# A change to a kernel

A Trainium2 kernel in raw Bass. Each change is traced through the code before it is run; then its result is given, and at the end why.

## The inputs

From the reference program:

~~~python
D_MODEL = 1024
BATCH = 1
SEQ = 512
DEPTH = 1
CHUNK = 64
N_LEFT_CHUNKS = 8
BAND = (N_LEFT_CHUNKS + 1) * CHUNK
HEAD_DIM = 64
N_HEADS_A = 8
N_HEADS_B = 8
WIDTH_A = N_HEADS_A * HEAD_DIM
WIDTH_B = N_HEADS_B * HEAD_DIM
POOL_WINDOWS = (2, 4, 8, 16)
N_POOL_GROUPS = len(POOL_WINDOWS)
POOL_GROUP_DIM = D_MODEL // 8
WIDTH_C = N_POOL_GROUPS * POOL_GROUP_DIM
N_BRANCHES = 3
MAX_REL_DIST = 2 * CHUNK
REL_TABLE = MAX_REL_DIST + CHUNK
D_FF = 2816
CONV_WIDTH = 3
Q_BLOCK = 128
EPS = 1e-6
IN_SIZES = (WIDTH_A, WIDTH_A, WIDTH_A, WIDTH_B, WIDTH_B, WIDTH_B, WIDTH_C,
            N_BRANCHES * D_MODEL)
IN_COLS = sum(IN_SIZES)
IN_SPLITS = [int(v) for v in np.cumsum(IN_SIZES)[:-1]]
kernel_name = "hybrid_chunk_causal_gated_branches"
_drawn_inputs = setup_inputs
def setup_inputs(seed: int = 0) -> dict:
    key = jax.random.key(seed)
    ks = jax.random.split(key, 20)
    f32 = jnp.float32
    n = lambda k, shape, s: jax.random.normal(k, shape, f32) * s
    L = DEPTH
    return {
        "x": n(ks[0], (BATCH, SEQ, D_MODEL), 1.0),
        "norm_mix": 1.0 + n(ks[1], (L, D_MODEL), 0.05),
        "w_in": n(ks[2], (L, D_MODEL, IN_COLS), D_MODEL ** -0.5),
        "b_gate": n(ks[3], (L, N_BRANCHES * D_MODEL), 0.1),
        "q_norm_a": 1.0 + n(ks[4], (L, HEAD_DIM), 0.05),
        "k_norm_a": 1.0 + n(ks[5], (L, HEAD_DIM), 0.05),
        "rel_bias_a": n(ks[6], (L, N_HEADS_A, REL_TABLE), 0.5),
        "w_pool": n(ks[7], (L, N_POOL_GROUPS, POOL_GROUP_DIM, POOL_GROUP_DIM), POOL_GROUP_DIM ** -0.5),
        "pool_scale": 1.0 + n(ks[8], (L, WIDTH_C), 0.1),
        "w_branch_a": n(ks[9], (L, WIDTH_A, D_MODEL), WIDTH_A ** -0.5),
        "w_branch_b": n(ks[10], (L, WIDTH_B, D_MODEL), WIDTH_B ** -0.5),
        "w_branch_c": n(ks[11], (L, WIDTH_C, D_MODEL), WIDTH_C ** -0.5),
        "w_out": n(ks[12], (L, D_MODEL, D_MODEL), D_MODEL ** -0.5),
        "norm_ffn": 1.0 + n(ks[13], (L, D_MODEL), 0.05),
        "w_up": n(ks[14], (L, D_MODEL, 2 * D_FF), D_MODEL ** -0.5),
        "conv_w": n(ks[15], (L, CONV_WIDTH, 2 * D_FF), CONV_WIDTH ** -0.5),
        "conv_b": n(ks[16], (L, 2 * D_FF), 0.02),
        "w_down": n(ks[17], (L, D_FF, D_MODEL), D_FF ** -0.5),
    }
def setup_inputs(seed=0):
    import zlib
    import numpy as np
    out = dict(_drawn_inputs(seed))
    spreads = {}
    factors = {'q_norm_a': 8.0, 'k_norm_a': 8.0, 'conv_b': 4.229}
    for name, (base, spread) in spreads.items():
        noise = np.random.default_rng([zlib.crc32(name.encode()), seed]).standard_normal(out[name].shape)
        drawn = base * np.exp(spread * noise) if base else spread * noise
        out[name] = __import__('jax').numpy.asarray(drawn.astype(out[name].dtype))
    for name, factor in factors.items():
        out[name] = (out[name] * factor).astype(out[name].dtype)
    return out
~~~

## The kernel

This version passes the check below. Parts that the changes do not touch are left out, as marked.

~~~python
import concourse.bass as bass
from concourse import mybir
from contextlib import ExitStack
FP32 = mybir.dt.float32
F32R = mybir.dt.float32r
ACT = mybir.ActivationFunctionType
ALU = mybir.AluOpType
P = 128
S = 512
TT = S // P
D = 1024
KD = D // P
HD = 64
PAIRS = 4
WB = 512
# ... lines 16 to 21 left out
MASKED = -1e30
WINDOWS = (2, 4, 8, 16)
GROUPS = (3, 2, 1, 0)
UNIT = KD * P
Q_A, K_A, V_A, Q_B, K_B, V_B, U_C, GATE = 0, 4, 8, 12, 16, 20, 24, 28
N_VA = 0
N_VB0 = 4
N_QK0 = 5
N_VB = 6
# ... lines 31 to 38 left out
T_OFF = (0, 512, 1024, 896)
SCORES = 1280
PROJ = (0, 1)
# ... lines 42 to 53 stand in the diff
    with ctx:
        def sb(name, shape, dt=FP32):
            return ctx.enter_context(nc.sbuf_tensor(name, shape, dt))
        def sem(name):
            return ctx.enter_context(nc.semaphore(name))
# ... lines 59 to 63 left out
        w_raw = sb("w_raw", [P, 2, UNIT])
        w_hi = sb("w_hi", [P, 2, UNIT], F32R)
        w_lo = sb("w_lo", [P, 2, UNIT], F32R)
        h_hi = sb("h_hi", [P, KD, S], F32R)
        h_lo = sb("h_lo", [P, KD, S], F32R)
        ident = sb("ident", [P, P])
        ones_heads = sb("ones_heads", [P, P], F32R)
        ones_all = sb("ones_all", [P, P], F32R)
        g_row = sb("g_row", [KD, P])
        g_mix = sb("g_mix", [P, KD])
# ... lines 74 to 76 left out
        tok = sb("tok", [P, 6, TT])
# ... lines 78 to 89 left out
        xt_hi, xt_lo = region(0, ("xt_hi", [P, KD, S], F32R), ("xt_lo", [P, KD, S], F32R))
        d_r_hi, d_r_lo, h_sum, squares, r_mix = region(
            38, ("d_r_hi", [P, TT, P], F32R), ("d_r_lo", [P, TT, P], F32R), ("h_sum", [P, KD, S], FP32),
            ("squares", [P, D], FP32), ("r_mix", [P, S], FP32))
        x_in, = region(64, ("x_in", [P, TT, D], FP32))
# ... lines 95 to 97 left out
        (v_a, v_b, bias_rev, pa1, qk_hi, qk_lo, pt_hi, pt_lo, v_st, pa0, qk_raw, sq, rn, nt, o_other, o_sum) = region(
            64, ("v_a", [P, TT, WB], FP32), ("v_b", [P, TT, WB], FP32), ("bias_rev", [P, 2, S], FP32),
            ("pa1", [P, 3 * P * 8], FP32),
            ("qk_hi", [P, 2, S], F32R), ("qk_lo", [P, 2, S], F32R),
            ("pt_hi", [P, SCORES], F32R), ("pt_lo", [P, SCORES], F32R),
            ("v_st", [P, 2, TT, P], F32R),
# ... lines 104 to 130 left out
        sq_x1, r_hi, r_lo = region(132, ("sq_x1", [P, D], FP32), ("r_hi", [P, TT, P], F32R), ("r_lo", [P, TT, P], F32R))
        a_hi, a_lo = region(124, ("a_hi", [P, 2, UNIT], F32R), ("a_lo", [P, 2, UNIT], F32R))
        out_sb, = region(92, ("out_sb", [P, 8, S], FP32))
        ps = ctx.enter_context(nc.psum_tensor("ps", [P, 8, S], FP32))
        sums_dram = nc.dram_tensor("down_sums", (NP, P, 4 * WB), FP32, kind="Internal").ap()
        frow_dram = nc.dram_tensor("rel_bias_rows", (8, REL_ROW), FP32, kind="Internal").ap()
        x_landed = [sem(f"x_landed{t}") for t in range(TT)]
        gmix_landed, gmix_in_psum, gmix_ready = sem("gmix_landed"), sem("gmix_in_psum"), sem("gmix_ready")
# ... lines 139 to 142 left out
        w_landed = [sem("w_landed0"), sem("w_landed1")]
        hi_ready, lo_ready, unit_done = sem("hi_ready"), sem("lo_ready"), sem("unit_done")
        const_step, const_ready, rows_zero = sem("const_step"), sem("const_ready"), sem("rows_zero")
# ... lines 146 to 151 stand in the diff
                                                          sem("h_lo_ready"))
        frow_step, frow_ready, bias_ready = sem("frow_step"), sem("frow_ready"), sem("bias_ready")
        v_b_half = sem("v_b_half")
        v_stored, v_b_stored = sem("v_stored"), sem("v_b_stored")
# ... lines 156 to 158 left out
        heads_step = sem("heads_step")
# ... lines 160 to 191 left out
        a_hi_ready, a_lo_ready = sem("a_hi_ready"), sem("a_lo_ready")
        p_done, c_ready, u_step, u_ready, out22_ready = (sem("p_done"), sem("c_ready"), sem("u_step"), sem("u_ready"),
                                                        sem("out22_ready"))
# ... lines 195 to 202 stand in the diff
            return slice(HD * h, HD * h + HD)
        def segs():
            return [(qt, S_OFF[qt], P * (qt + 1)) for qt in (3, 2, 1, 0)]
        def seg2(qt):
            return S_OFF[qt] + (0, 1, 2, 3)[(3, 2, 0, 1).index(qt)]
# ... lines 208 to 213 stand in the diff
        wu_v = w_up[0].rearrange("(k p) (j c) -> p k j c", p=P, c=P)
        wd_v = w_down[0].rearrange("(q k p) (h c) -> p q k h c", k=2, p=P, h=2)
        sums_v = sums_dram.rearrange("q p (j c) -> p q j c", c=WB)
        act_pairs = act_sb[:, :, :].rearrange("p (q k) c -> p q (k c)", k=2)
        d_raw = [w_raw[:, :, :], w_raw2[:, :, :]]
        d_whi = [w_hi[:, :, :], h_hi[:, 0:4, :].rearrange("p (u k) c -> p u (k c)", u=2)]
        d_wlo = [w_lo[:, :, :], h_lo[:, 0:4, :].rearrange("p (u k) c -> p u (k c)", u=2)]
        out_v = out[0].rearrange("(t p) (h d) -> p t h d", p=P, h=2)
        @block.sync
        def _(sp):
            def x_load(t):
                sp.dma_start(x_in[:, t, :], xw[:, t, :]).then_inc(x_landed[t], 16)
            def load(n, slot, halves):
                if not (isinstance(n, int) and n < 2):
                    sp.wait_ge(lo_ready, n - 1)
                for i, src in enumerate(halves):
                    k, c = src.shape[1], src.shape[-1]
                    dst = w_raw[:, slot, i * k * c:(i + 1) * k * c].rearrange("p (k c) -> p k c", k=k)
                    sp.dma_start(dst, src).then_inc(w_landed[slot], 16)
            def cols(n, slot, view, j):
                load(n, slot, [view[:, 0:4, j, :], view[:, 4:8, j, :]])
# ... lines 235 to 241 stand in the diff
            values(N_VA + 2, 2, V_A * P)
            sp.wait_ge(rows_zero, 1)
            for src, (t, c), n in ((conv_w[0, 0], CW0, 44), (conv_w[0, 1], CW1, 44), (b_gate[0], BG, 24),
                                   (norm_ffn[0], GF, 8), (conv_w[0, 2], CW2, 44),
                                   (conv_b[0], CB, 44), (pool_scale[0], PSC, 4)):
                sp.dma_start(rows[c:c + n, t, :], src.rearrange("(r c) -> r c", c=P)).then_inc(rows_landed, 16)
            for src, (t, c) in ((q_norm_a, GQ), (k_norm_a, GK)):
                for i in range(2):
                    sp.dma_start(rows[c:c + 1, t, i * HD:(i + 1) * HD], src[:, :]).then_inc(rows_landed, 16)
            sp.dma_start(frow[:, 1, 0:REL], rel_bias_a[0]).then_inc(rel_landed, 16)
            values(N_VA + 3, 3, V_A * P)
            values(N_VB0, 0, V_B * P)
# ... lines 254 to 272 left out
            sp.wait_ge(negmax_ready, 8 * TT)
            sp.dma_start(wp_raw[:, :, :], w_pool[0].rearrange("g c e -> c g e")).then_inc(wp_landed, 16)
# ... lines 275 to 283 left out
            sp.wait_ge(pl_ready, 4)
            sp.dma_start(x_re[:, :, :], xw).then_inc(xre_landed, 16)
# ... lines 286 to 288 left out
            def sums_store(p):
                sp.wait_ge(t_ready, p + 1)
# ... lines 291 to 297 left out
            sp.wait_ge(unit_done, N_OUT)
# ... lines 299 to 317 left out
            def down_load(m, e, u, first, halves):
                if first and e == 0:
                    sp.wait_ge(lo_ready, N_DOWN - 1 + u)
                elif not first:
                    sp.wait_ge(d_lo, m - 3)
                for i, (dst, src) in enumerate(halves):
                    sp.dma_start(dst, src).then_inc(d_landed[2 * e + u], 16)
            def unit_half(e, u, i):
                return d_raw[e][:, u:u + 1, i * WB:i * WB + WB]
            def load_x(step, e, first=False):
                sp.wait_ge(t_stored, step * 16 + 16)
# ... lines 329 to 347 left out
            sp.wait_ge(out22_ready, 1)
            sp.dma_start(out_v[:, 2:4, 1, :], out_sb[:, 5:8:2, :]).then_inc(out_stored, 16)
            for i, b8 in enumerate((0, 2, 1, 3, 4)):
                sp.wait_ge(out_ready, i + 1)
                sp.dma_start(out_v[:, b8 // 2, b8 % 2, :], out_sb[:, b8, :]).then_inc(out_stored, 16)
            sp.wait_ge(out_ready, 6)
            sp.dma_start(out_v[:, 3, 0, 0:HT], out_sb[:, 6, 0:HT]).then_inc(out_stored, 16)
            sp.wait_ge(out_stored, 8 * 16)
        @block.gpsimd
        def _(pool):
            pool.memset(rows[:, :, :], 0.0).then_inc(rows_zero, 1)
            pool.memset(ident[:, :], 0.0).then_inc(const_step, 1)
# ... lines 360 to 407 left out
            with pool.Fori(0, KF // 2) as jj:
                for i in range(2):
                    j = jj * 2 + i
                    pool.wait_ge(sg_ready, j + 1)
                    pool.tensor_tensor(sg[:, i, :], sg[:, i, :], conv_out[:, 2 * i, :], ALU.mult).then_inc(silu_ready, 1)
                    pool.wait_ge(silu_ready, j + 1)
                    pool.wait_ge(conv_done, j * 2 + 2)
                    pool.tensor_tensor(act_sb[:, j, :],
                                       sg[:, i, :], conv_out[:, 2 * i + 1, :], ALU.mult).then_inc(act_ready, 1)
        @block.scalar
        def _(act_e):
            a = act_e
            act = nc.scalar.activation
            def hi(n, slot):
                a.wait_ge(w_landed[slot], ((n // 2 + 1) * 32) if isinstance(n, int) else 0)
                if not (isinstance(n, int) and n < 2):
                    a.wait_ge(unit_done, n - 1)
                act(w_hi[:, slot, :], w_raw[:, slot, :], ACT.Copy).then_inc(hi_ready, 1)
            def hi_at(n, slot, half):
                a.wait_ge(w_landed[slot], half * 32 + 32)
                a.wait_ge(unit_done, n - 1)
                act(w_hi[:, slot, :], w_raw[:, slot, :], ACT.Copy).then_inc(hi_ready, 1)
# ... lines 430 to 463 stand in the diff
            act(tok[:, 3, :], tok[:, 2, :], ACT.Exp, scale=-0.5).then_inc(exp0_done, 1)
            values_hi(N_VA + 3, 3)
            values_hi(N_VB0, 0)
            a.wait_ge(r_mix_in_psum, 1)
            act(r_mix[:, :], ps[:, R_BANK, :], ACT.Copy).then_inc(r_mix_ready, 1)
            def h_split_hi(k):
                a.wait_ge(h_sum_ready, k + 2)
                act(h_hi[:, k:k + 2, :], h_sum[:, k:k + 2, :], ACT.Copy).then_inc(h_hi_ready, 2)
# ... lines 472 to 474 left out
            for t in range(TT):
                last = act(v_a[:, t, :], ps[:, V_A_BANKS[t], :], ACT.Copy, scale=tok[:, 5, t:t + 1])
            last.then_inc(v_stored, 1)
# ... lines 478 to 481 left out
            def proj_a(t, i, bank, used, prev):
# ... lines 483 to 487 left out
                act(qk_raw[:, i, :], ps[:, bank, :], ACT.Copy).then_inc(proj_raw, 1)
            def norms_a(pair, bank=SS_BANK):
                a.wait_ge(ss_done, pair * 2 + 2)
                act(rn[:, :, :], ps[:, bank:bank + 2, :], ACT.Ln, scale=1.0 / HD, bias=eps[:, :]).then_inc(lnq_done, 1)
                a.wait_ge(lnq_done, pair + 1)
                act(rn[:, :, :], rn[:, :, :], ACT.Exp, scale=-0.5).then_inc(expq_done, 1)
            def hat_hi(t, i):
                a.wait_ge(hat_ready, t + 1)
                act(qk_hi[:, i, :], qk_raw[:, i, :], ACT.Copy).then_inc(qk_hi_ready, 1)
            hi(N_QK0 + 1, 0)
            proj_a(0, 0, QK0_BANK, N_QK0 + 1, False)
# ... lines 499 to 516 stand in the diff
                    for i, (qt, c, n) in enumerate(segs()):
                        a.wait_ge(negmax_ready, hh * 4 + (i + 1))
                        act(pa[h][:, c:c + n], pa[h][:, c:c + n], ACT.Exp, scale=-1.0, bias=hstat[:, h, 0, qt:qt + 1],
                            accum_out=hstat[:, h, 1, qt:qt + 1]).then_inc(exp_done, 1)
                else:
# ... lines 522 to 524 left out
                    act(keep[h][:, :], flat, ACT.Sigmoid, scale=-0.125).then_inc(keep_done, 1)
                    act(pa[h][:, 0:SCORES], flat, ACT.Sigmoid, scale=0.125).then_inc(beta_done, 1)
            def v_split_hi(s, v, pair):
                if not (isinstance(s, int) and s == 0):
                    a.wait_ge(pv_done, s * 2)
                for h in range(2):
                    last = act(v_st[:, h, :, own(h)], v[:, :, bass.ds(pair * P + h * HD, HD)], ACT.Copy)
                last.then_inc(v_hi_ready, 1)
            def pt_split_hi(s, h, first):
# ... lines 534 to 537 left out
                act(pt_hi[:, :], flat, ACT.Copy).then_inc(pt_hi_ready, 1)
            def o_part(s, h):
# ... lines 540 to 542 left out
                act(o_other[own(1 - h), :], ps[own(1 - h), HEAD[h], :], ACT.Copy).then_inc(o_part_ready, 1)
            def o_split_hi(s):
                a.wait_ge(o_sum_ready, s * 2 + 2)
                act(o_hi[:, s, :], o_sum[:, :], ACT.Copy).then_inc(o_hi_ready, 1)
# ... lines 547 to 550 left out
            def slot_a(s, proj):
# ... lines 552 to 560 left out
                else:
                    a.wait_ge(unit_done, b + 1)
                    act(qk_hi[:, 0, :], ps[:, PROJ[0], :], ACT.Copy).then_inc(qk_hi_ready, 1)
# ... lines 564 to 566 left out
                else:
                    a.wait_ge(unit_done, b + 2)
                    act(qk_hi[:, 1, :], ps[:, PROJ[1], :], ACT.Copy).then_inc(qk_hi_ready, 1)
# ... lines 570 to 587 left out
            def slot_b(s):
# ... lines 589 to 593 left out
                act(qk_hi[:, 0, :], ps[:, PROJ[0], :], ACT.Copy).then_inc(qk_hi_ready, 1)
# ... lines 595 to 597 left out
                act(qk_hi[:, 1, :], ps[:, PROJ[1], :], ACT.Copy).then_inc(qk_hi_ready, 1)
# ... lines 599 to 619 left out
            def u_store(i, bank):
# ... lines 621 to 623 left out
                act(u_pad[:, GROUPS[i], 16:16 + S], ps[:, bank, :], ACT.Copy).then_inc(u_stored, 1)
# ... lines 625 to 632 left out
            act(wp_hi[:, :, :], wp_raw[:, :, :], ACT.Copy).then_inc(wp_hi_ready, 1)
            def pl_hi_split(i):
# ... lines 635 to 637 left out
                act(pl_hi[:, i % 2, :], pl[:, :], ACT.Copy).then_inc(pl_hi_ready, 1)
            def oc_split_hi(i):
                a.wait_ge(mix_done, i + 1)
                g = GROUPS[i]
                act(oc_hi[:, g, :], ps[:, MIX + i, :], ACT.Copy, scale=pcol(PSC, g)).then_inc(oc_hi_ready, 1)
# ... lines 643 to 661 left out
            with a.Fori(0, KD // 2) as mm:
                for i in range(2):
# ... lines 664 to 676 left out
                    act(m_hi[:, m, :], mg[:, 0, :], ACT.Copy).then_inc(m_hi_ready, 1)
            a.preload_act_table_set("natural_log_exp_and_others")
            def x1_square(t):
                a.wait_ge(x1_ready, t + 1 if t < TT - 1 else TT + 1)
                act(sq_x1[:, :], x1[:, t, :], ACT.Square, accum_out=tok[:, 0, t:t + 1]).then_inc(x1_ssq, 1)
# ... lines 682 to 688 left out
            for k in range(KD):
                a.wait_ge(x1_t_done, k + 1)
                act(h_hi[:, k, :], ps[:, k, :], ACT.Copy, scale=pcol(GF, k)).then_inc(h2_hi, 1)
            x1_square(2)
            x1_square(3)
            act(tok[:, 2, :], tok[:, 0, :], ACT.Ln, scale=1.0 / D, bias=eps[:, :]).then_inc(x1_ln, 1)
            a.wait_ge(x1_ln, 1)
            act(tok[:, 3, :], tok[:, 2, :], ACT.Exp, scale=-0.5).then_inc(x1_exp, 1)
# ... lines 697 to 699 left out
            act(r_ffn[:, :], ps[:, 4, :], ACT.Copy).then_inc(r_ready, 1)
# ... lines 701 to 719 left out
            def down_hi(m, e, u, use, wide=UNIT):
# ... lines 721 to 725 left out
                act(d_whi[e][:, u, 0:wide], d_raw[e][:, u, 0:wide], ACT.Copy).then_inc(d_hi, 1)
            def a_hi_x(step, e):
# ... lines 728 to 730 left out
                act(a_hi[:, e, 0:S], act_sb[:, step * 2, :], ACT.Copy).then_inc(a_hi_ready, 1)
                act(a_hi[:, e, S:UNIT], s13[:, e, :], ACT.Copy).then_inc(a_hi_ready, 1)
            def a_hi_y(p, e):
                a.wait_ge(s4_ready, p + 1)
                a.wait_ge(d_done, p * 2 + (2 * NP - 2))
                act(a_hi[:, e, 0:3 * HT], act_pairs[:, p, HT:4 * HT], ACT.Copy).then_inc(a_hi_ready, 2)
# ... lines 737 to 760 left out
            act(c1[:, :, :], ps[:, 4:6, :], ACT.Copy).then_inc(c_ready, 1)
            a.wait_ge(d_done, 2 * NP - 1)
            act(c5[:, :, :], ps[:, 6:8, :], ACT.Copy).then_inc(c_ready, 1)
            down_hi(2 * NP + 2, 0, 0, 6)
            a.wait_ge(p_done, 2)
            act(c6[:, :, :], ps[:, 0:2, :], ACT.Copy).then_inc(c_ready, 1)
            a_hi_y(1, 0)
            down_hi(2 * NP + 3, 0, 1, 6, WB)
            with a.Fori(0, 4) as kk:
                prepare_y(kk * 2 + 2, 1, kk + 6)
                prepare_y(kk * 2 + 3, 0, kk + 7)
# ... lines 772 to 775 left out
        def _(d):
            v = nc.vector
            def lo(n, slot):
                d.wait_ge(hi_ready, n + 1)
                v.tensor_tensor(w_lo[:, slot, :], w_raw[:, slot, :], r32(w_hi[:, slot, :]), ALU.subtract)\
                    .then_inc(lo_ready, 1)
            v.memset(r32(ones_heads[:, :]), 0.0).then_inc(heads_step, 1)
            d.wait_ge(heads_step, 1)
            v.memset(r32(ones_heads[0:HD, 0:HD]), 1.0)
# ... lines 785 to 794 stand in the diff
                    c = slice(i * WB, i * WB + WB)
                    last = v.scalar_tensor_tensor(out=w_lo[:, u % 2, c], in0=w_raw[:, u % 2, c],
                                                  scalar=g_mix[:, 2 * u + i:2 * u + i + 1], in1=r32(w_hi[:, u % 2, c]),
                                                  op0=ALU.mult, op1=ALU.subtract)
                last.then_inc(lo_ready, 1)
            def parts_added(k):
# ... lines 801 to 814 stand in the diff
            v.tensor_scalar(ms, tok[:, 0, :], -0.5 / D, -0.5 * EPS, ALU.mult, ALU.add).then_inc(tok_step, 1)
            d.wait_ge(exp0_done, 1)
            d.wait_ge(tok_step, 1)
            v.tensor_tensor(c, r, r, ALU.mult).then_inc(tok_step, 1)
            d.wait_ge(tok_step, 2)
# ... lines 820 to 825 stand in the diff
            last.then_inc(tok_step, 1)
            d.wait_ge(tok_step, 4)
            for t in range(TT):
# ... lines 829 to 835 stand in the diff
            v.tensor_scalar(frow[:, 0, 64:64 + REL], frow[:, 1, 0:REL], 8.0, None, ALU.mult).then_inc(frow_ready, 1)
            d.wait_ge(frow_ready, 1)
            v.tensor_copy(frow[:, 0, 0:64], frow[:, 0, 64:65].to_broadcast([8, 64])).then_inc(frow_ready, 1)
            v.tensor_copy(frow[:, 0, 64 + REL:], frow[:, 0, 63 + REL:64 + REL].to_broadcast([8, REL_ROW - 64 - REL]))\
                .then_inc(frow_ready, 1)
            def squares_lo(t, i):
                d.wait_ge(proj_sq, t + 1)
                v.tensor_tensor(qk_lo[:, i, :], sq[:, i, :], r32(qk_hi[:, i, :]), ALU.subtract).then_inc(sq_lo_ready, 1)
            def newton(pair, bank=SS_BANK):
                d.wait_ge(expq_done, pair + 1)
                v.tensor_tensor(nt[:, :, :], rn[:, :, :], rn[:, :, :], ALU.mult).then_inc(newton_step, 1)
                d.wait_ge(newton_step, pair * 3 + 1)
                v.scalar_tensor_tensor(out=nt[:, :, :], in0=ps[:, bank:bank + 2, :], scalar=HD * EPS, in1=nt[:, :, :],
                                       op0=ALU.add, op1=ALU.mult).then_inc(newton_step, 1)
                d.wait_ge(newton_step, pair * 3 + 2)
                v.scalar_tensor_tensor(out=nt[:, :, :], in0=nt[:, :, :], scalar=-3.0 * HD, in1=rn[:, :, :],
                                       op0=ALU.add, op1=ALU.mult).then_inc(newton_step, 1)
            def hat(pair, i):
                d.wait_ge(newton_step, pair * 3 + 3)
                d.wait_ge(proj_raw, pair * 2 + i + 1)
                v.scalar_tensor_tensor(out=qk_raw[:, i, :], in0=qk_raw[:, i, :], scalar=qk_gain[:, i:i + 1],
                                       in1=nt[:, i, :], op0=ALU.mult, op1=ALU.mult).then_inc(hat_ready, 1)
# ... lines 858 to 865 left out
            v.tensor_scalar(qk_gain[:, :], par[:, GQ[0], GQ[1]:GQ[1] + 2], -0.5 / HD, None, ALU.mult).then_inc(gain_ready, 1)
# ... lines 867 to 869 left out
            for k in range(KD):
                v.scalar_tensor_tensor(out=h_sum[:, k, :], in0=h_sum[:, k, :], scalar=g_mix[:, k:k + 1], in1=r_mix[:, :],
                                       op0=ALU.mult, op1=ALU.mult).then_inc(h_sum_ready, 1)
            lo(N_QK0, 1)
            for k in range(0, KD, 2):
                d.wait_ge(h_hi_ready, k + 2)
                v.tensor_tensor(h_lo[:, k:k + 2, :], h_sum[:, k:k + 2, :], r32(h_hi[:, k:k + 2, :]), ALU.subtract)\
                    .then_inc(h_lo_ready, 2)
            lo(N_QK0 + 1, 0)
            squares_lo(0, 0)
# ... lines 880 to 896 stand in the diff
            def softmax_logits(s, h):
                for qt, c, n in segs():
                    v.tensor_tensor_reduce(out=pa[h][:, c:c + n], in0=scores_of(h, c, n), in1=bias_rev[:, h, n - 1::-1],
                                           scale=-0.125, scalar=-MASKED, op0=ALU.add, op1=ALU.min,
                                           accum_out=hstat[:, h, 0, qt:qt + 1]).then_inc(negmax_ready, 1)
            def softmax_scale(s, h):
                hh = s * 2 + h
                for i, (qt, c, n) in enumerate(segs()):
# ... lines 905 to 907 left out
                    last = v.tensor_scalar(pa[h][:, c:c + n], pa[h][:, c:c + n], hstat[:, h, 2, qt:qt + 1], None, ALU.mult)
# ... lines 909 to 934 left out
            def pt_split_lo(s, h):
                d.wait_ge(pt_hi_ready, s * 2 + h + 1)
                v.tensor_tensor(pt_lo[:, :], scores_of(h, 0, SCORES), r32(pt_hi[:, :]), ALU.subtract).then_inc(pt_lo_ready, 1)
# ... lines 938 to 943 left out
            def o_split_lo(s):
                d.wait_ge(o_hi_ready, s + 1)
                v.tensor_tensor(o_lo[:, s, :], o_sum[:, :], r32(o_hi[:, s, :]), ALU.subtract).then_inc(o_lo_ready, 1)
# ... lines 947 to 1039 left out
            v.tensor_tensor(wp_lo[:, :, :], wp_raw[:, :, :], r32(wp_hi[:, :, :]), ALU.subtract).then_inc(wp_lo_ready, 1)
            d.wait_ge(inv_step, 3)
            def pooled(i):
# ... lines 1043 to 1048 left out
                v.scalar_tensor_tensor(out=pl[:, :], in0=sums[:, 16:], scalar=1.0 / w, in1=u_pad[:, g, 16:],
                                       op0=ALU.mult, op1=ALU.subtract).then_inc(pl_step, 1)
                d.wait_ge(pl_step, 2 * i + 1)
                v.tensor_tensor(pl[:, 0:w - 1], sums[:, 16:15 + w], inv[:, 2, 0:w - 1], ALU.mult).then_inc(pl_step, 1)
# ... lines 1053 to 1153 left out
            v.scalar_tensor_tensor(out=r1, in0=c, scalar=1.5, in1=r, op0=ALU.add, op1=ALU.mult).then_inc(ffn_step, 1)
# ... lines 1155 to 1167 left out
            def taps(jj, i, gv):
# ... lines 1169 to 1171 left out
                v.scalar_tensor_tensor(out=conv_out[:, e, :], in0=conv_in[:, e, 1:1 + S], scalar=pcol(CW1, j + KF * gv),
                                       in1=conv_out[:, e, :], op0=ALU.mult, op1=ALU.add).then_inc(tap1_done, 1)
                d.wait_ge(tap1_done, count)
                v.scalar_tensor_tensor(out=conv_out[:, e, :], in0=conv_in[:, e, 0:S], scalar=pcol(CW0, j + KF * gv),
                                       in1=conv_out[:, e, :], op0=ALU.mult, op1=ALU.add).then_inc(conv_done, 1)
            def conv_input(jj, i, gv):
                n, e = jj * 4 + (N_UP + 2 * i), 2 * i + gv
                d.wait_ge(unit_done, n + gv + 1)
                v.tensor_tensor(conv_in[:, e, 2:2 + S], ps[:, e, :], r_ffn[:, :], ALU.mult).then_inc(cin_ready, 1)
# ... lines 1181 to 1212 left out
            def s_x(step, e):
# ... lines 1214 to 1218 left out
                v.tensor_tensor(s13[:, e, HT:S], a11, a21, ALU.subtract).then_inc(s_step, 1)
                d.wait_ge(s_step, step * 3 + 2)
                v.tensor_tensor(a21, s13[:, e, 0:HT], a11, ALU.subtract).then_inc(s_step, 1)
# ... lines 1222 to 1228 left out
            def s4(p):
                a21, a12 = act_sb[:, p * 2, HT:S], act_sb[:, p * 2 + 1, 0:HT]
                d.wait_ge(a_lo_ready, p * 2 + 2 * NP)
                v.tensor_tensor(a21, a12, a21, ALU.subtract).then_inc(s4_ready, 1)
# ... lines 1233 to 1297 left out
        def _(pe):
            mm3 = nc.tensor.matmul
            def product(dst, l_hi, l_lo, r_hi, r_lo, start, stop, **kw):
                mm3(dst, l_hi, r_lo, start=start, stop=False, **kw)
                mm3(dst, l_hi, r_hi, start=False, stop=False, **kw)
                return mm3(dst, l_lo, r_hi, start=False, stop=stop, **kw)
            def tile_of(n, slot, bank, channels_ready=None, midway=None, midway_at=KD // 2):
                pe.wait_ge(lo_ready, n + 1)
                for k in range(KD):
                    c = slice(k * P, k * P + P)
                    if channels_ready is not None:
                        pe.wait_ge(channels_ready, k + 1)
                    if midway is not None and k == midway_at:
                        midway()
# ... lines 1312 to 1364 stand in the diff
            pe.wait_ge(v_stored, 1)
            tile_of(N_QK0, 1, QK0_BANK, channels_ready=h_lo_ready)
            tile_of(N_QK0 + 1, 0, QK0_BANK + 1)
            def sumsq(t, i, bank):
                pe.wait_ge(sq_lo_ready, t + 1)
                mm3(ps[:, bank, :], ones_heads[:, :], qk_lo[:, i, :], start=True, stop=False)
                mm3(ps[:, bank, :], ones_heads[:, :], qk_hi[:, i, :], start=False, stop=True).then_inc(ss_done, 1)
            values(N_VB + 1, V_B_BANKS, 1)
            sumsq(0, 0, SS0_BANK)
            sumsq(1, 1, SS0_BANK + 1)
            values(N_VB + 2, V_B_BANKS, 2)
            values(N_VB + 3, V_B_BANKS, 3)
# ... lines 1377 to 1393 left out
            def transposes(s, h):
                pe.wait_ge(p_ready, s * 2 + h + 1)
                flat = ps[:, HEAD[h]:HEAD[h] + 3, :].rearrange("p b c -> p (b c)")
                for kt in range(TT):
                    for qt in range(kt, TT):
                        c = T_OFF[kt] + P * (qt - kt)
                        last = nc.tensor.transpose(flat[:, c:c + P],
                                                   pa[h][:, S_OFF[qt] + kt * P:S_OFF[qt] + kt * P + P], ident[:, :])
                last.then_inc(t_done, 1)
            def output(s, h):
# ... lines 1404 to 1406 left out
                for kt in range(TT):
                    n = S - P * kt
                    c = slice(T_OFF[kt], T_OFF[kt] + n)
                    mm3(ps[:, HEAD[h], P * kt:S], v_st[:, h, kt, :], pt_lo[:, c], start=kt == 0, stop=False)
                    last = mm3(ps[:, HEAD[h], P * kt:S], v_st[:, h, kt, :], pt_hi[:, c], start=False, stop=kt == TT - 1)
                last.then_inc(pv_done, 1)
# ... lines 1413 to 1425 stand in the diff
                b = s * 4 + N_SLOT
                t = s * 2 + 2
                slot_begin(s, "A")
# ... lines 1429 to 1491 left out
            def merge(mm, i, first):
# ... lines 1493 to 1496 left out
                pe.wait_ge(lo_ready, n + 1)
# ... lines 1498 to 1513 left out
                pe.wait_ge(lo_ready, n + 3)
# ... lines 1515 to 1524 left out
            def out_unit(k, slot, first=False, last=False):
                pe.wait_ge(lo_ready, k + (N_OUT + 1))
# ... lines 1527 to 1557 left out
            def spread_r():
                pe.wait_ge(diag_ready, 1)
                mm3(ps[:, 4, :], ones_all[:, :], r_lo[:, :, :], start=True, stop=False)
                mm3(ps[:, 4, :], ones_all[:, :], r_hi[:, :, :], start=False, stop=True).then_inc(r_in_psum, 1)
            def up(jj, first):
                for i in range(2):
                    for gv in range(2):
# ... lines 1565 to 1567 left out
                        tile_of(jj * 4 + (N_UP + e), gv, e, channels_ready=h2_lo if first and e == 0 else None,
                                midway=spread_r if first and e == 1 else None, midway_at=KD - 2)
# ... lines 1570 to 1641 left out
~~~

## The check

Each version is built for the chip and then run in the instruction-level simulator with its race detector on. The run must end, and the outputs must be finite and agree with the reference within bounds. A version can fail by a data race, a semaphore race, a deadlock, NaN or inf, wrong values, a read of memory that it has not written, or a refusal by the build. The simulator fills memory that was never written with NaN and refuses most reads of bytes that still belong to an earlier tile. The race detector takes semaphore waits and drains, with what follows from them, as order. Queue order serves between TensorE's matmuls and transposes, except in the row-tile case below; on another engine it does not order a compute instruction's write after an earlier compute instruction's read, whatever the distance. It also counts as data races, when nothing orders them, two engines on one PSUM bank and 32-partition quadrant, reads included; two matmuls from different row tiles of one tiling mode into one bank and quadrant; and two Pool instructions in which different Q7 cores both read or both write the same 16 partitions, the cores being counted from each operand's start partition. A wait on an engine's compute instruction covers its earlier compute instructions. Most reads of SBUF or PSUM bytes last written under another tensor's name are refused, padding included.

## Change 1, to the kernel above

~~~diff
--- before.py
+++ after.py
@@ -42,12 +42,12 @@
 HEAD = (5, 2)
 V_A_BANKS = (2, 3, 4, 5)
 V_B_BANKS = (6, 7, 0, 1)
-X_BANKS = (6, 0)
+X_BANKS = (6, 7, 0, 1)
 R_BANK, PAR_BANK = 6, 7
 QK0_BANK, SS0_BANK = 2, 4
 SS_BANK = 6
 MIX = 4
-WARM = 24
+WARM = 8
 def build(nc, x, norm_mix, w_in, b_gate, q_norm_a, k_norm_a, rel_bias_a, w_pool, pool_scale,
           w_branch_a, w_branch_b, w_branch_c, w_out, norm_ffn, w_up, conv_w, conv_b, w_down, out):
     ctx = ExitStack()
@@ -146,6 +146,7 @@
         par_in_psum, par_ready = sem("par_in_psum"), sem("par_ready")
         ssq_done, ln_done, exp0_done, tok_step, rstd_ready = (sem("ssq_done"), sem("ln_done"), sem("exp0_done"),
                                                               sem("tok_step"), sem("rstd_ready"))
+        first_landed, first_hi_ready, first_lo_ready = sem("first_landed"), sem("first_hi_ready"), sem("first_lo_ready")
         xt_done, xt_hi_ready, xt_lo_ready = sem("xt_done"), sem("xt_hi_ready"), sem("xt_lo_ready")
         d_r_ready, r_mix_in_psum, r_mix_ready = sem("d_r_ready"), sem("r_mix_in_psum"), sem("r_mix_ready")
         h_sum_step, h_sum_ready, h_hi_ready, h_lo_ready = (sem("h_sum_step"), sem("h_sum_ready"), sem("h_hi_ready"),
@@ -195,8 +196,9 @@
         bank_done, out_ready, out_stored = sem("bank_done"), sem("out_ready"), sem("out_stored")
         block = ctx.enter_context(nc.Block())
         def x_turned(t):
-            b = X_BANKS[t % 2]
-            return ps[:, b:b + 2, :].rearrange("p b (k c) -> p (b k) c", c=P)
+            return ps[:, X_BANKS[t], :].rearrange("p (k c) -> p k c", c=P)
+        def x_split(buf, t, g):
+            return buf[:, 4 * g:4 * g + 4, t * P:t * P + P]
         def r32(ap):
             return ap.bitcast(FP32)
         def own(h):
@@ -208,6 +210,7 @@
         xw = x[0].rearrange("(t p) d -> p t d", p=P)
         win_v = w_in[0].rearrange("(k p) (j c) -> p k j c", p=P, c=P)
         win_c = w_in[0].rearrange("(k p) c -> p k c", p=P)
+        win_v0 = win_c[:, 0:2, V_A * P:V_A * P + WB]
         wa_v, wb_v, wc_v = (w[0].rearrange("(k p) (j c) -> p k j c", p=P, c=P)
                             for w in (w_branch_a, w_branch_b, w_branch_c))
         wo_v = w_out[0].rearrange("(k p) (h c) -> p k h c", p=P, h=2)
@@ -235,7 +238,9 @@
             def values(n, u, c0):
                 load(n, u % 2, [win_c[:, 2 * u + i:2 * u + i + 1, c0:c0 + WB] for i in range(2)])
             x_load(0)
-            values(N_VA, 0, V_A * P)
+            sp.dma_start(w_raw[:, 0, 0:WB], win_v0[:, 0, :]).then_inc(first_landed, 16)
+            for r in (slice(0, HD), slice(HD, P)):
+                sp.dma_start(w_raw[r, 0, WB:UNIT], win_v0[r, 1, :]).then_inc(w_landed[0], 16)
             for t in range(1, TT):
                 x_load(t)
             values(N_VA + 1, 1, V_A * P)
@@ -430,34 +435,43 @@
             a.dma_start(g_row[:, :], norm_mix[0].rearrange("(k c) -> k c", c=P)).then_inc(gmix_landed, 16)
             a.preload_act_table_set("natural_log_exp_and_others")
             a.wait_ge(const_ready, 1)
-            def xt_split_hi(t):
-                a.wait_ge(xt_done, t + 1)
-                act(xt_hi[:, :, t * P:t * P + P], x_turned(t), ACT.Copy).then_inc(xt_hi_ready, 1)
+            def xt_split_hi(t, g):
+                a.wait_ge(xt_done, TT * g + t + 1)
+                act(x_split(xt_hi, t, g), x_turned(t), ACT.Copy).then_inc(xt_hi_ready, 1)
             def values_hi(n, u):
                 a.wait_ge(w_landed[u % 2], (n // 2 + 1) * 32)
-                if n == 0:
-                    a.wait_ge(gmix_ready, 1)
                 if n >= 2:
                     a.wait_ge(unit_done, n - 1)
                 for i in range(2):
                     c = slice(i * WB, i * WB + WB)
                     last = act(w_hi[:, u % 2, c], w_raw[:, u % 2, c], ACT.Copy, scale=g_mix[:, 2 * u + i:2 * u + i + 1])
                 last.then_inc(hi_ready, 1)
+            def first_hi(i):
+                if i == 0:
+                    a.wait_ge(first_landed, 16)
+                else:
+                    a.wait_ge(w_landed[0], 32)
+                c = slice(i * WB, i * WB + WB)
+                return act(w_hi[:, 0, c], w_raw[:, 0, c], ACT.Copy, scale=g_mix[:, i:i + 1])
             def square(t):
                 a.wait_ge(x_landed[t], 16)
                 if t:
                     a.wait_ge(ssq_done, t)
                 act(squares[:, :], x_in[:, t, :], ACT.Square, accum_out=tok[:, 0, t:t + 1]).then_inc(ssq_done, 1)
-            xt_split_hi(0)
-            values_hi(N_VA, 0)
+            xt_split_hi(0, 0)
+            a.wait_ge(gmix_ready, 1)
+            first_hi(0).then_inc(first_hi_ready, 1)
+            first_hi(1).then_inc(hi_ready, 1)
             for t in range(1, TT):
-                xt_split_hi(t)
+                xt_split_hi(t, 0)
             values_hi(N_VA + 1, 1)
-            square(0)
-            square(1)
+            xt_split_hi(0, 1)
+            xt_split_hi(1, 1)
             values_hi(N_VA + 2, 2)
-            square(2)
-            square(3)
+            xt_split_hi(2, 1)
+            xt_split_hi(3, 1)
+            for t in range(TT):
+                square(t)
             a.wait_ge(ssq_done, TT)
             act(tok[:, 2, :], tok[:, 0, :], ACT.Ln, scale=1.0 / D, bias=eps[:, :]).then_inc(ln_done, 1)
             a.wait_ge(ln_done, 1)
@@ -499,18 +513,20 @@
             values_hi(N_VB + 1, 1)
             proj_a(1, 1, QK0_BANK + 1, N_QK0 + 2, False)
             values_hi(N_VB + 2, 2)
+            values_hi(N_VB + 3, 3)
             norms_a(0, SS0_BANK)
-            values_hi(N_VB + 3, 3)
             hat_hi(0, 0)
             hat_hi(1, 1)
             after(N_VB + 2)
+            a.wait_ge(v_b_half, 1)
+            act(v_b[:, 1, :], ps[:, V_B_BANKS[1], :], ACT.Copy, scale=tok[:, 5, 1:2]).then_inc(v_stored, 1)
             a.wait_ge(unit_done, N_VB + 4)
             for t in (2, 3):
                 last = act(v_b[:, t, :], ps[:, V_B_BANKS[t], :], ACT.Copy, scale=tok[:, 5, t:t + 1])
             last.then_inc(v_stored, 1)
             after(N_VB + 3)
             a.wait_ge(par_ready, 1)
-            a.wait_ge(v_stored, 2)
+            a.wait_ge(v_stored, 3)
             def attn_probs(s, h, branch):
                 hh = s * 2 + h
                 if branch == "A":
@@ -785,10 +801,14 @@
             v.memset(r32(ones_heads[HD:P, HD:P]), 1.0).then_inc(heads_step, 1)
             d.wait_ge(gmix_in_psum, 1)
             v.tensor_copy(g_mix[:, :], ps[:, 0, 0:KD]).then_inc(gmix_ready, 1)
-            def xt_split_lo(t):
-                d.wait_ge(xt_hi_ready, t + 1)
-                v.tensor_tensor(xt_lo[:, :, t * P:t * P + P], x_turned(t), r32(xt_hi[:, :, t * P:t * P + P]), ALU.subtract)\
+            def xt_split_lo(t, g):
+                d.wait_ge(xt_hi_ready, TT * g + t + 1)
+                v.tensor_tensor(x_split(xt_lo, t, g), x_turned(t), r32(x_split(xt_hi, t, g)), ALU.subtract)\
                     .then_inc(xt_lo_ready, 1)
+            def first_lo(i):
+                c = slice(i * WB, i * WB + WB)
+                return v.scalar_tensor_tensor(out=w_lo[:, 0, c], in0=w_raw[:, 0, c], scalar=g_mix[:, i:i + 1],
+                                              in1=r32(w_hi[:, 0, c]), op0=ALU.mult, op1=ALU.subtract)
             def values_lo(n, u):
                 d.wait_ge(hi_ready, n + 1)
                 for i in range(2):
@@ -801,14 +821,21 @@
                 v.tensor_tensor(h_sum[:, k:k + 2, :], r32(xt_hi[:, k:k + 2, :]), r32(xt_lo[:, k:k + 2, :]), ALU.add)\
                     .then_inc(h_sum_step, 1)
             d.wait_ge(gmix_ready, 1)
-            xt_split_lo(0)
-            values_lo(N_VA, 0)
+            xt_split_lo(0, 0)
+            d.wait_ge(first_hi_ready, 1)
+            first_lo(0).then_inc(first_lo_ready, 1)
+            d.wait_ge(hi_ready, N_VA + 1)
+            first_lo(1).then_inc(lo_ready, 1)
             for t in range(1, TT):
-                xt_split_lo(t)
+                xt_split_lo(t, 0)
             values_lo(N_VA + 1, 1)
-            d.wait_ge(xt_lo_ready, TT)
+            xt_split_lo(0, 1)
+            xt_split_lo(1, 1)
+            values_lo(N_VA + 2, 2)
+            xt_split_lo(2, 1)
+            xt_split_lo(3, 1)
+            d.wait_ge(xt_lo_ready, 2 * TT)
             parts_added(0)
-            values_lo(N_VA + 2, 2)
             parts_added(2)
             ms, r, c, r1 = (tok[:, i, :] for i in (1, 3, 4, 5))
             d.wait_ge(ssq_done, TT)
@@ -820,6 +847,7 @@
             v.tensor_tensor(c, c, ms, ALU.mult).then_inc(tok_step, 1)
             d.wait_ge(tok_step, 3)
             v.scalar_tensor_tensor(out=r1, in0=c, scalar=1.5, in1=r, op0=ALU.add, op1=ALU.mult).then_inc(rstd_ready, 1)
+            values_lo(N_VA + 3, 3)
             d.wait_ge(rstd_ready, 1)
             for t in range(TT):
                 last = v.tensor_scalar(d_r_hi[:, t, :], ident[:, :], tok[:, 5, t:t + 1], None, ALU.mult)
@@ -829,7 +857,6 @@
                 last = v.scalar_tensor_tensor(out=d_r_lo[:, t, :], in0=ident[:, :], scalar=tok[:, 5, t:t + 1],
                                               in1=r32(d_r_hi[:, t, :]), op0=ALU.mult, op1=ALU.subtract)
             last.then_inc(d_r_ready, 1)
-            values_lo(N_VA + 3, 3)
             parts_added(4)
             parts_added(6)
             d.wait_ge(rel_landed, 16)
@@ -880,17 +907,15 @@
             values_lo(N_VB + 1, 1)
             squares_lo(1, 1)
             values_lo(N_VB + 2, 2)
+            values_lo(N_VB + 3, 3)
             newton(0, SS0_BANK)
             hat(0, 0)
             hat(0, 1)
-            values_lo(N_VB + 3, 3)
             hat_lo(0, 0)
             hat_lo(1, 1)
             lo(N_VB + 4, 0)
             d.wait_ge(v_b_half, 1)
-            for t in (0, 1):
-                last = v.tensor_scalar(v_b[:, t, :], ps[:, V_B_BANKS[t], :], tok[:, 5, t:t + 1], None, ALU.mult)
-            last.then_inc(v_b_stored, 1)
+            v.tensor_scalar(v_b[:, 0, :], ps[:, V_B_BANKS[0], :], tok[:, 5, 0:1], None, ALU.mult).then_inc(v_b_stored, 1)
             lo(N_VB + 5, 1)
             def scores_of(h, c, n):
                 return ps[:, HEAD[h]:HEAD[h] + 3, :].rearrange("p b c -> p (b c)")[:, c:c + n]
@@ -1312,53 +1337,63 @@
                     last = product(ps[:, bank, :], w_hi[:, slot, c], w_lo[:, slot, c], h_hi[:, k, :], h_lo[:, k, :],
                                    k == 0, k == KD - 1)
                 last.then_inc(unit_done, 1)
-            pe.wait_ge(heads_step, 2)
-            for _ in range(WARM):
-                mm3(ps[:, 2, 0:P], ones_heads[:, :], ones_heads[:, :], start=True, stop=True)
             pe.wait_ge(const_ready, 1)
             pe.wait_ge(gmix_landed, 16)
             nc.tensor.transpose(ps[:, 0, 0:KD], g_row[:, :], ident[0:KD, 0:KD]).then_inc(gmix_in_psum, 1)
-            def x_transposes(t):
-                pe.wait_ge(x_landed[t], 16)
-                if t == 1:
+            def x_transposes(t, g):
+                if g == 0:
+                    pe.wait_ge(x_landed[t], 16)
+                else:
+                    pe.wait_ge(xt_lo_ready, t + 1)
+                if (t, g) == (2, 0):
                     pe.wait_ge(gmix_ready, 1)
-                if t >= 2:
-                    pe.wait_ge(xt_lo_ready, t - 1)
-                for k in range(KD):
-                    last = nc.tensor.transpose(x_turned(t)[:, k, :], x_in[:, t, k * P:k * P + P], ident[:, :])
+                for k in range(4 * g, 4 * g + 4):
+                    last = nc.tensor.transpose(x_turned(t)[:, k % 4, :], x_in[:, t, k * P:k * P + P], ident[:, :])
                 last.then_inc(xt_done, 1)
             def value_product(bank, k, t, c, slot):
                 tk = slice(t * P, t * P + P)
                 return product(ps[:, bank, :], xt_hi[:, k, tk], xt_lo[:, k, tk], w_hi[:, slot, c], w_lo[:, slot, c],
                                k == 0, k == KD - 1)
-            def values(n, banks, u):
+            def values(n, banks, u, midway=None):
                 pe.wait_ge(lo_ready, n + 1)
                 for kk in range(2):
+                    if kk == 1 and midway is not None:
+                        midway()
                     for t in range(TT):
                         last = value_product(banks[t], 2 * u + kk, t, slice(kk * WB, kk * WB + WB), u % 2)
                         if n == N_VB + 3 and kk == 1 and t == 1:
                             last.then_inc(v_b_half, 1)
                 last.then_inc(unit_done, 1)
-            for t in range(3):
-                x_transposes(t)
-            pe.wait_ge(lo_ready, N_VA + 1)
+            x_transposes(0, 0)
+            pe.wait_ge(heads_step, 2)
+            for _ in range(WARM):
+                mm3(ps[:, V_A_BANKS[0], 0:P], ones_heads[:, :], ones_heads[:, :], start=True, stop=True)
             for t in range(TT):
                 pe.wait_ge(xt_lo_ready, t + 1)
                 for kk in range(2):
+                    if t == 0 and kk == 0:
+                        pe.wait_ge(first_lo_ready, 1)
+                    elif t == 0:
+                        x_transposes(1, 0)
+                        pe.wait_ge(lo_ready, N_VA + 1)
                     last = value_product(V_A_BANKS[t], kk, t, slice(kk * WB, kk * WB + WB), 0)
-                if t == 0:
-                    x_transposes(3)
+                if t < 2:
+                    x_transposes(t + 2, 0)
             last.then_inc(unit_done, 1)
+            for t in range(TT):
+                x_transposes(t, 1)
             values(N_VA + 1, V_A_BANKS, 1)
+            pe.wait_ge(xt_lo_ready, 2 * TT)
             values(N_VA + 2, V_A_BANKS, 2)
             pe.wait_ge(rows_landed, 11 * 16)
             for t in range(2):
                 last = nc.tensor.transpose(ps[:, PAR_BANK, t * P:t * P + P], rows[:, t, :], ident[:, :])
             last.then_inc(par_in_psum, 1)
-            pe.wait_ge(d_r_ready, 1)
-            mm3(ps[:, R_BANK, :], ones_all[:, :], d_r_lo[:, :, :], start=True, stop=False)
-            mm3(ps[:, R_BANK, :], ones_all[:, :], d_r_hi[:, :, :], start=False, stop=True).then_inc(r_mix_in_psum, 1)
-            values(N_VA + 3, V_A_BANKS, 3)
+            def spread_r_mix():
+                pe.wait_ge(d_r_ready, 1)
+                mm3(ps[:, R_BANK, :], ones_all[:, :], d_r_lo[:, :, :], start=True, stop=False)
+                mm3(ps[:, R_BANK, :], ones_all[:, :], d_r_hi[:, :, :], start=False, stop=True).then_inc(r_mix_in_psum, 1)
+            values(N_VA + 3, V_A_BANKS, 3, midway=spread_r_mix)
             pe.wait_ge(r_mix_ready, 1)
             pe.wait_ge(par_ready, 1)
             values(N_VB0, V_B_BANKS, 0)
@@ -1413,13 +1448,13 @@
             def slot_begin(s, attn):
                 pe.wait_ge(qk_lo_ready, s * 2 + 2)
                 if isinstance(s, int) and s == 0:
-                    pe.wait_ge(v_stored, 1)
+                    pe.wait_ge(v_stored, 2)
                     pe.wait_ge(v_b_stored, 1)
                 else:
                     pe.wait_ge(o_sum_ready, s * 2)
                 scores(s, attn)
                 if isinstance(s, int) and s == 0:
-                    pe.wait_ge(v_stored, 2)
+                    pe.wait_ge(v_stored, 3)
                 else:
                     pe.wait_ge(gate_stored, s * 2 - 1)
             def slot_a(s, proj):
~~~

### Trace

1. Hunks in order:
   - `X_BANKS` becomes (6, 7, 0, 1), one bank per token tile; `WARM` drops from 24 to 8.
   - Three semaphores are added: `first_landed`, `first_hi_ready`, `first_lo_ready`.
   - `x_turned(t)` is one bank of four 128-column blocks; `x_split` picks four channel blocks of `xt_hi`/`xt_lo`; `win_v0` views the first weight unit.
   - SP loads unit 0 as one half on `first_landed` and two 64-row pieces on `w_landed[0]`.
   - ACT runs `xt_split_hi(t, g)` and `first_hi`, with the squares last.
   - ACT moves `values_hi(N_VB + 3, 3)` ahead of `norms_a` and gains a `v_b[:, 1]` copy; its own `v_stored` wait goes from 2 to 3.
   - DVE mirrors this with `first_lo`; `values_lo` of units 2, 3 and `N_VB + 3` move; it now stores only `v_b[:, 0]`.
   - PE delays the warm-up, splits transposes by g, uses bank 2 for the warm-up and runs `spread_r_mix` midway in unit 3.
   - `slot_begin` waits go from 1, 2 to 2, 3.

2. Shapes. `ps[:, X_BANKS[t], :]` rearranges 512 into k=4, c=128, and `x_split` gives [P, 4, 128]. The index `k % 4` over 4g..4g+3 covers 0..3. For SP, `w_raw[:, 0, 0:WB]` is [P, 512] against `win_v0[:, 0, :]`, and the pieces are [64, 512] at rows 0:64 and 64:128. All 1024 columns of slot 0 are written.

3. Do the `w_landed[0]` counts still work? Two DMAs give 32, unit 2 gives 64, unit 4 gives 96. `first_hi(1)` waits for 32 and `values_hi` asks 64 and 96. The two pieces share a semaphore, but only their full sum is awaited. Unit 2's load waits `lo_ready` 1, incremented by `first_lo(1)`, which waits `hi_ready` 1, incremented after the ACT wait for 32. That increment therefore cannot fill the earlier wait. The same chain frees `w_raw` slot 0, since `lo_ready` 1 also covers `first_lo(0)`.

4. The gain column. `first_hi(0)` reads `g_mix`; ACT has `a.wait_ge(gmix_ready, 1)` just before. DVE waits `gmix_ready` before `xt_split_lo(0, 0)`. The PE transpose producing it keeps `const_ready` and `gmix_landed`.

5. Bank 0 holds the gain transpose that DVE reads. Could an x transpose hit it early? (0,0) writes bank 6 and (1,0) bank 7. (2,0) writes bank 0 after `if (t, g) == (2, 0): pe.wait_ge(gmix_ready, 1)`. (3,0) is bank 1.

6. PE start by hand. (0,0) gives `xt_done` 1. The warm-up waits `heads_step` 2 and writes bank 2, which nobody reads yet; the first value product there has start=True. The loop with t=0 waits `xt_lo_ready` 1 and `first_lo_ready` 1, multiplies k=0, issues (1,0), waits `lo_ready` 1, multiplies k=1, then issues (2,0). t=1 waits 2, then issues (3,0). t=2 and t=3 wait 3 and 4. `xt_done` reaches 4 in t order, matching `TT * g + t + 1`.

7. Is there a cycle here? ACT order is hi(0,0), `first_hi` 0 and 1, then hi(1,0) on `xt_done` 2. PE issues (1,0) after `first_lo_ready` and before its wait for `lo_ready` 1. DVE needs `xt_hi_ready` 1, then `first_hi_ready` 1, then `hi_ready` 1, all ahead of ACT's wait for `xt_done` 2. (2,0) needs `lo_ready` 1, already due. The chain advances.

8. The second pass overwrites banks 6, 7, 0, 1. (t,1) waits `xt_lo_ready` t+1; that subtract waited the matching `xt_hi_ready`, so both readers are finished. ACT and DVE read a given bank in turn: DVE waits for ACT's split, while ACT moves to another bank. The next ACT read of a bank waits `xt_done` 5 and up, which follows the DVE read through PE.

9. Products: unit 1 uses k=2,3, in g=0, complete at `xt_lo_ready` 4. Unit 2 uses k=4,5 and follows `pe.wait_ge(xt_lo_ready, 2 * TT)`. Unit 3 uses k=6,7. The same wait protects banks 7 (`PAR_BANK`), 6 (`R_BANK`) and 0,1 (`V_B_BANKS`).

10. Progress of units 1 and 2. ACT `values_hi(1)` follows hi(3,0); DVE follows in like order. `values_hi(2)` waits `unit_done` 1, given before the g=1 transposes. PE's wait for 8 needs hi/lo (2,1),(3,1), behind unit 2's split, which needs no later PE work. `parts_added(0)` follows DVE's own wait for 8, which closes its read of `xt_lo`.

11. Squares now come later. `x_in` shares 64..80 KiB with `v_a` and `v_b`. ACT waits `ssq_done` 4 before Ln, so its later `v_a` writes are ordered after its `x_in` reads. DVE also waits `ssq_done` 4 before any `v_b` write. The PE g=1 transposes precede `r_mix_in_psum`, awaited by ACT, on a queue where matmuls complete in order. `squares` is protected by `a.wait_ge(ssq_done, t)`.

12. DVE `values_lo(3)` now stands before the diagonals. It needs `hi_ready` 4: ACT after Exp, with `w_landed[1]` 64 and `unit_done` 2. Neither needs `d_r_ready`. PE's unit 3 waits `lo_ready` 4, runs k=6, then `d_r_ready`, which DVE reaches next. ACT waits `r_mix_in_psum` only after `values_hi(4)`, needing `unit_done` 3. No cycle arises.

13. Does the midway spread disturb open sums? It uses start=True in bank 6, while the open groups are in banks 2..5. The Trainium skill's PSUM page limits the clearing of written bits to the output's own bank and quadrants, so the four sums survive.

14. Unit 9 ahead of `norms_a`. `values_hi(9, 3)` needs `w_landed[1]` 160 and `unit_done` 8, that is unit 7, which PE runs before `sumsq`. SP's load needs `lo_ready` 8. DVE's `values_lo(9)` needs `hi_ready` 10. Newton later reads banks 4,5; PE's scores reuse bank 5 only after `qk_lo_ready` 2, behind newton and hat. Lines 254 to 272 of SP are left out and are not guessed at.

15. The `v_b` hand-over. `v_b_half` comes at kk=1, t=1 of unit 9, so banks 6 and 7 are final. DVE reads bank 6, ACT bank 7, and PE goes on in banks 0 and 1, so no bank is shared. `v_stored` runs 1 (`v_a`), 2 (`v_b` 1), 3 (`v_b` 2,3). `slot_begin` waits 2 plus `v_b_stored` 1 before scores, then 3. ACT waits 3 before reading its own `v_b` writes. Banks 0,1 are read by ACT only after `unit_done` 10. `tok[:, 5]` was already read by ACT for `v_a`.

16. Is any other waiter on `v_stored` stale? PE's first wait, for 1, still means `v_a`. No other printed one asks for the old 2; left-out lines cannot be judged.

17. Arithmetic is unchanged: the same three-term products and the same k order per bank, so values should agree as before. Three more semaphores are taken from the 256 on the core, of which some are reserved.

18. Weighing: no printed line breaks. The riskiest new access is the g=1 transpose over a bank that ACT and DVE read, closed by `pe.wait_ge(xt_lo_ready, t + 1)`; next is ACT's bank 7 copy, closed by `v_b_half` and `v_stored` 2. The forecast is a pass, with the left-out lines as the remaining doubt.

Verdict before the run: it passes the check (chance of passing: 87 in 100).

### Result

The version passed the check.

## Why change 1 passed

A near version failed with a semaphore race:

~~~text
SemaphoreRace: Activation (I-895) waits for semaphore $113 w_landed0 >= 16, which can be met by SP (I-53) (incremented it to 16) and also by SP (I-54) (incremented it to 32): on hardware the wait may pass after either.
~~~

From that version to this one:

~~~diff
--- before.py
+++ after.py
@@ -147,5 +147,5 @@
         ssq_done, ln_done, exp0_done, tok_step, rstd_ready = (sem("ssq_done"), sem("ln_done"), sem("exp0_done"),
                                                               sem("tok_step"), sem("rstd_ready"))
-        first_hi_ready, first_lo_ready = sem("first_hi_ready"), sem("first_lo_ready")
+        first_landed, first_hi_ready, first_lo_ready = sem("first_landed"), sem("first_hi_ready"), sem("first_lo_ready")
         xt_done, xt_hi_ready, xt_lo_ready = sem("xt_done"), sem("xt_hi_ready"), sem("xt_lo_ready")
         d_r_ready, r_mix_in_psum, r_mix_ready = sem("d_r_ready"), sem("r_mix_in_psum"), sem("r_mix_ready")
@@ -211,4 +211,5 @@
         win_v = w_in[0].rearrange("(k p) (j c) -> p k j c", p=P, c=P)
         win_c = w_in[0].rearrange("(k p) c -> p k c", p=P)
+        win_v0 = win_c[:, 0:2, V_A * P:V_A * P + WB]
         wa_v, wb_v, wc_v = (w[0].rearrange("(k p) (j c) -> p k j c", p=P, c=P)
                             for w in (w_branch_a, w_branch_b, w_branch_c))
@@ -238,5 +239,7 @@
                 load(n, u % 2, [win_c[:, 2 * u + i:2 * u + i + 1, c0:c0 + WB] for i in range(2)])
             x_load(0)
-            values(N_VA, 0, V_A * P)
+            sp.dma_start(w_raw[:, 0, 0:WB], win_v0[:, 0, :]).then_inc(first_landed, 16)
+            for r in (slice(0, HD), slice(HD, P)):
+                sp.dma_start(w_raw[r, 0, WB:UNIT], win_v0[r, 1, :]).then_inc(w_landed[0], 16)
             for t in range(1, TT):
                 x_load(t)
@@ -445,5 +448,8 @@
                 last.then_inc(hi_ready, 1)
             def first_hi(i):
-                a.wait_ge(w_landed[0], 16 * i + 16)
+                if i == 0:
+                    a.wait_ge(first_landed, 16)
+                else:
+                    a.wait_ge(w_landed[0], 32)
                 c = slice(i * WB, i * WB + WB)
                 return act(w_hi[:, 0, c], w_raw[:, 0, c], ACT.Copy, scale=g_mix[:, i:i + 1])
~~~

The place that could most easily have broken is the first weight unit, whose two halves ACT now takes separately. `first_hi(0)` may start once columns `0:WB` of `w_raw` slot 0 have landed, and it waits `a.wait_ge(first_landed, 16)`. Exactly one DMA increments that semaphore. The other half arrives as two 64-row pieces on `w_landed[0]`, and `first_hi(1)` waits for 32, their full sum, so no partial count is used. Unit 2's increments on that semaphore come only after `lo_ready` 1, which follows that wait.

In the near version `first_hi` used `a.wait_ge(w_landed[0], 16 * i + 16)` while `values(N_VA, 0, V_A * P)` put both half-loads on the one semaphore. For i = 0 that is the message's `w_landed0 >= 16`, which I-53 or I-54 can meet. The rule comes from the message. The Trainium skill's DMA page supports it: engines finish independently, and two DMAs in flight on one semaphore can fill the count before the first has landed. On a chip `first_hi(0)` could then read stale columns (not run). The kernel before the change waited for 32, the sum of both loads, before reading either half.

The trace in hindsight. The forecast was right. Step 3 decided it: unit 0's second half gives 2 × 16 = 32 on `w_landed[0]`, units 2 and 4 bring 64 and 96, and "only their full sum is awaited". It lists the DMAs on that semaphore but does not say in words that `first_landed` has a single DMA; step 1 shows it. Step 18 ranked the g=1 transposes as the riskiest access, while the near version broke at the first-half wait. Steps 14, 16 and 18 left doubt on left-out lines; the pass settles that doubt for the simulator and its race detector.

To carry over. When a load is split so that a consumer can start on its first part, check that the wait for that part, and any wait on a shared semaphore, counts every increment of its semaphore except those ordered after the wait or after the increments it counts.
